# A change to a kernel

A Trainium2 kernel in raw Bass. Each change is traced through the code before it is run; then its result is given, and at the end why.

## The inputs

From the reference program:

~~~python
D_MODEL = 1024
BATCH = 1
SEQ = 512
DEPTH = 2
HEAD_DIM = 64
ROT_DIM = HEAD_DIM // 4
ROPE_THETA = 500000.0
NORM_EPS = 1e-6
Q_BLOCK = 128
D_FF = 2816
SB_HEADS = 4
NSA_HEADS = 8
NSA_GROUPS = 2
NSA_HPG = NSA_HEADS // NSA_GROUPS
NSA_CMP_LEN = 32
NSA_CMP_STRIDE = 16
NSA_CMP_HIDDEN = 2 * HEAD_DIM
NSA_SEL_LEN = 64
NSA_SEL_N = 16
NSA_WINDOW = 512
NSA_FORCED_SCORE = 1.0e4
DSA_HEADS = 4
DSA_IDX_HEADS = 8
DSA_IDX_DIM = 32
DSA_IDX_ROT = DSA_IDX_DIM // 4
DSA_TOPK = 256
SB_W = SB_HEADS * HEAD_DIM
NSA_QW = NSA_HEADS * HEAD_DIM
NSA_KVW = NSA_GROUPS * HEAD_DIM
DSA_QW = DSA_HEADS * HEAD_DIM
IN_WIDTHS = (SB_W, SB_W, SB_W,
             NSA_QW, NSA_KVW, NSA_KVW, NSA_KVW, NSA_KVW, NSA_KVW, NSA_KVW, 3 * NSA_HEADS,
             DSA_QW, HEAD_DIM, HEAD_DIM, DSA_IDX_HEADS * DSA_IDX_DIM, DSA_IDX_DIM, DSA_IDX_HEADS)
D_IN = sum(IN_WIDTHS)
DEPTH_2 = 1
HEADS_PER_GROUP = 8
DILATED_GROUPS = ((128, 1), (512, 4), (2048, 16))
N_GROUPS = len(DILATED_GROUPS)
def setup_inputs(seed=0):
    out = dict(first_inputs(seed))
    for name, value in second_inputs(seed + 1).items():
        if name != "x":
            out[name + "_2"] = value
    return out
def setup_inputs(seed=0):
    import zlib
    import numpy as np
    out = dict(_drawn_inputs(seed))
    spreads = {}
    factors = {'ffn1_norm': 2.922,
     'nsa_q_norm': 8.0,
     'nsa_k_norm': 8.0,
     'dsa_q_norm': 8.0,
     'dsa_k_norm': 8.0,
     'ffn2_norm': 4.012,
     'b_glu_2': 24.033,
     'b_conv_ln_2': 24.805,
     'rel_bias_table_2': 8.0,
     'g_pre_mix_2': 8.0,
     'b_dw_2': 31.689,
     'g_conv_ln_2': 8.0,
     'b_conv_out_2': 37.349,
     'g_post_mix_2': 8.0,
     'g_pre_ffn_2': 7.27,
     'g_post_ffn_2': 8.0}
    for name, (base, spread) in spreads.items():
        noise = np.random.default_rng([zlib.crc32(name.encode()), seed]).standard_normal(out[name].shape)
        drawn = base * np.exp(spread * noise) if base else spread * noise
        out[name] = jnp.asarray(drawn.astype(out[name].dtype))
    for name, factor in factors.items():
        out[name] = (out[name] * factor).astype(out[name].dtype)
    return out
~~~

## The kernel

This version passes the check below. Parts that the changes do not touch are left out, as marked.

~~~python
# ... lines 1 to 4 stand in the diff
from concourse import mybir
P = 128
F32 = mybir.dt.float32
F32R = mybir.dt.float32r
ALU = mybir.AluOpType
ACT = mybir.ActivationFunctionType
AX = mybir.AxisListType
D, S, L = 1024, 512, 2
KD = D // P
TB = S // P
DFF = 2816
FT = DFF // P
# ... lines 17 to 19 left out
UNIT = 8 * P
SLOTS = 4
AHEAD = 3
GATE_UNITS, GATE_SLOTS = 16, 2
FFN_UNITS = 2 * FT + KD * 3
HD, G, SB_H = 64, 2, 4
STRIDE, NC = 16, 32
# ... lines 27 to 39 left out
        self.nc, self.at, self.most = nc, start, start
    def tensor(self, name, cols, dtype=F32):
        t = self.nc.alloc_sbuf_tensor_at(name, [P, cols], dtype, offset=self.at)
        self.at += -(-cols * 4 // 32) * 32
        assert self.at <= 229368, (name, self.at)
        return t
def program(nc, A, out, layers=L, dumps=()):
# ... lines 47 to 54 left out
    w_hi, w_lo = [], []
# ... lines 56 to 64 left out
    val = [fixed.tensor(f"val{i}", S) for i in range(2)]
# ... lines 66 to 79 left out
    rs_full = mix.tensor("rstd_full", S)
    part3 = Place(nc, mix.at)
    o_hi = part3.tensor("o_hi", KD * S, F32R)
    o_lo = part3.tensor("o_lo", KD * S, F32R)
    m_hi = part3.tensor("m_hi", KD * S, F32R)
    m_lo = part3.tensor("m_lo", KD * S, F32R)
# ... lines 86 to 99 left out
    zn = [part1.tensor(f"zn{i}", 512) for i in range(TB)]
# ... lines 101 to 103 left out
    hid = [part1.tensor(f"hid{i}", NC if i < 2 else P) for i in range(4)]
# ... lines 105 to 107 left out
    relu, neg_s, index_s = val, sq, ssq
# ... lines 109 to 118 left out
    cmp_t, gate_z = idle.tensor("cmp_t", 256), idle.tensor("gate_z", S)
# ... lines 120 to 122 left out
    assert tables.at <= heads_at
    cmp_m, top8 = idle.tensor("cmp_m", 16), idle.tensor("top8", 8)
    assert idle.at <= w_idle_at + 2 * (SLOTS - GATE_SLOTS) * UNIT * 4
# ... lines 126 to 133 stand in the diff
    def pe_t(q):
        return gn[:, 1408 + q * STRIDE:1408 + (q + 1) * STRIDE]
# ... lines 136 to 152 left out
    merge = Place(nc, blk.at)
# ... lines 154 to 174 left out
    gates_kept = nc.dram_tensor("gates_kept", (GATE_UNITS, P, S), F32, kind="Internal").ap()
# ... lines 176 to 179 left out
    def tile(t, k, n=S):
        return t[:, k * n:(k + 1) * n]
    bank = [nc.alloc_psum_tensor(f"bank{i}", [P, S], F32) for i in range(8)]
    o_bank = bank[5][:, 256:256 + HD]
    sem = nc.alloc_semaphore
    gains_loaded, consts_loaded = sem("gains_loaded"), sem("constants_loaded")
    loaded = [sem(f"x_loaded{i}") for i in range(4)]
    raw_full = [sem(f"raw_full{s}") for s in range(SLOTS)]
# ... lines 188 to 200 stand in the diff
        s[n] = sem(n)
    nums = [v.num for v in s.values()]
    assert nums == list(range(nums[0], nums[0] + len(nums)))
# ... lines 204 to 213 left out
    def split_hi(act, r, u):
        act.wait_ge(raw_full[u % SLOTS], 16 * (r + u // SLOTS + 1))
        if not isinstance(r, int) or r * SLOTS + u >= SLOTS:
            act.wait_ge(unit_used, SLOTS * r + u - (SLOTS - 1) + 1)
        nc.scalar.activation(w_hi[u % SLOTS][:], raw[u % SLOTS][:], ACT.Copy).then_inc(unit_hi, 1)
# ... lines 219 to 222 left out
    def three(out_ap, w_h, w_l, r_h, r_l, first, last):
        nc.tensor.matmul(out_ap, w_h, r_h, start=first, stop=False)
        nc.tensor.matmul(out_ap, w_h, r_l, start=False, stop=False)
        return nc.tensor.matmul(out_ap, w_l, r_h, start=False, stop=last)
    def unit_product(pe, r, u, dst, hi, lo, k0=0, n=8, first=True, last=True, late=None, each=None):
        pe.wait_ge(unit_lo, SLOTS * r + u + 1)
        for k in range(n):
            w = slice(k * P, (k + 1) * P)
            if late is not None and k == n - 1:
                pe.wait_ge(late, n)
            if each is not None:
                pe.wait_ge(each, k + 1)
            mm = three(dst, w_hi[u % SLOTS][:, w], w_lo[u % SLOTS][:, w], tile(hi, k0 + k), tile(lo, k0 + k),
                       first and k == 0, last and k == n - 1)
        mm.then_inc(unit_used, 1)
# ... lines 238 to 261 left out
    def stats_act(act, use, eps, sums=None):
# ... lines 263 to 273 left out
        nc.scalar.activation(hk, xk, ACT.Copy, scale=gain).then_inc(s["h_hi"], 1)
# ... lines 275 to 278 left out
    def ffn_pe(pe, f, r, post=False):
# ... lines 280 to 306 left out
        rd = r + FT // 2
# ... lines 308 to 316 left out
    def ffn_act(act, f, r, g=None, last=False):
# ... lines 318 to 327 left out
        rd = r + FT // 2
# ... lines 329 to 343 left out
    def ffn_dve(dve, f, r, g=None, last=False):
# ... lines 345 to 349 left out
        dve.sem_inc(s["x_new"], 2)
# ... lines 351 to 358 left out
                        nc.vector.tensor_tensor(silu[t][:], bank[t][:], rs_ffn[:], ALU.mult).then_inc(s["gate"], 1)
# ... lines 360 to 369 left out
        rd = r + FT // 2
# ... lines 371 to 394 left out
    def sum_squares(pool, use=0):
        for m in range(KD):
            pool.wait_ge(s["sq"], KD * use + m + 1)
            pool.wait_ge(s["ssq_add"], (KD + 2) * use + m + 2)
            nc.gpsimd.tensor_tensor(ssq[:], ssq[:], sq[m % 2][:], ALU.add).then_inc(s["ssq_add"], 1)
# ... lines 400 to 402 left out
    def natural_unit(pe, r, u, banks, k0, nk, cols, first, last):
        pe.wait_ge(unit_lo, SLOTS * r + u + 1)
        for k in range(nk):
            w = slice(k * cols, (k + 1) * cols)
            for b in range(TB):
                t = slice((k0 + k) * S + b * P, (k0 + k) * S + (b + 1) * P)
                mm = three(bank[banks[b]][:, 0:cols], h_hi[:, t], h_lo[:, t], w_hi[u % SLOTS][:, w],
                           w_lo[u % SLOTS][:, w], first and k == 0, last and k == nk - 1)
        mm.then_inc(unit_used, 1)
    def transposes(pe, c, b):
        pe.wait_ge(s["roped"], 4 * c + b + 1)
        for j in range(4):
            mm = nc.tensor.transpose(bank[chunk_banks(c)[b]][:, j * P:(j + 1) * P], zn[b][:, j * P:(j + 1) * P], ident)
        mm.then_inc(s["turned"], 1)
    TURN_AFTER = {15: [(0, 0), (0, 1)], 16: [(0, 2)], 17: [(0, 3)], 19: [(1, 0), (1, 1)], 20: [(1, 2)], 21: [(1, 3)],
                  23: [(2, 0), (2, 1)], 24: [(2, 2)], 25: [(2, 3)]}
# ... lines 419 to 426 stand in the diff
            w, h = ((w_h, h_hi), (w_h, h_lo), (w_l, h_hi))[i % 3]
            mm = nc.tensor.matmul(bank[7][:], w[:, k], tile(h, i // 3), start=(i == 0), stop=(i == 23), skip_group_check=True)
        if end == 24:
            mm.then_inc(unit_used, 1)
    def mix1_pe(pe, f, r):
        unit_product(pe, r, 0, bank[0][:], h_hi, h_lo, each=s["h_lo"])
        fence(pe, f)
        sum_pe(pe)
        for u in range(1, 6):
            unit_product(pe, r, u, bank[u][:], h_hi, h_lo)
            if u == 1:
                spread_pe(pe, 0)
        for u in range(6, 24):
            c = (u - 10) // 4 if u < 22 else 3
            j = (u - 10) % 4 if u < 22 else u - 22
            if j == 0:
                if c == -1:
                    pe.wait_ge(s["x_val"], 4)
                elif c == 0:
                    pe.wait_ge(s["sb_out"], 4)
                elif c == 1:
                    pe.wait_ge(s["v_out"], TB)
                elif c == 2:
                    pe.wait_ge(s["t_out"], TB)
                else:
                    pe.wait_ge(s["t_out"], 2 * TB)
# ... lines 453 to 458 left out
        pe.wait_ge(s["x_lo"], 4)
        pe.wait_ge(s["small_out"], TB)
        for u in range(24, 32):
            kv, part = (u - 24) // 4, (u - 24) % 4
# ... lines 463 to 499 left out
        nc.tensor.transpose(bank[5][:, 0:NC], kcn[0:NC, 0:P], ident[0:NC, 0:NC]).then_inc(s["cmp_turned"], 1)
    def mix1_act(act, f, r, l):
# ... lines 502 to 508 left out
        for u in range(32):
# ... lines 510 to 538 left out
            for c in range(3):
                for b, at in enumerate((14, 14, 15, 15)):
                    if u == at + 4 * c:
                        n = norm_heads[c]
                        act.wait_ge(s["head_sum"], 4 * c + b + 1)
                        nc.scalar.activation(hstd[:, b * 8:b * 8 + n], hss[:, b * 8:b * 8 + n], ACT.Sqrt,
                                             bias=eps_col[:, 0:1], scale=1.0 / HD).then_inc(s["head_std"], 1)
            if u == 23:
                act.wait_ge(unit_used, SLOTS * r + u + 1 + 1)
                for b in range(TB):
                    nc.scalar.activation(small[:, b * SMALL:(b + 1) * SMALL], bank[chunk_banks(3)[b]][:, 0:SMALL], ACT.Copy, scale=rstd_col(b)).then_inc(s["small_out"], 1)
            if u == 25:
                act.wait_ge(s["small_out"], TB)
                sm = small[:].rearrange("p (b c) -> p b c", b=TB)
                nc.scalar.activation(sm[:, :, GATE:GATE + 24], sm[:, :, GATE:GATE + 24], ACT.Sigmoid).then_inc(s["gates"], 1)
            if u == 30:
                act.wait_ge(s["cmp_keys"], 1)
                nc.scalar.activation(kcn[0:NC, 0:P], bank[2][0:NC, 0:P], ACT.Copy).then_inc(s["zn"], 1)
            if u == 31:
                act.wait_ge(s["head_sum"], 13)
                nc.scalar.activation(hstd[0:NC, 0:2], hss[0:NC, 0:2], ACT.Sqrt, bias=eps_col[0:NC, 0:1],
                                     scale=1.0 / HD).then_inc(s["head_std"], 1)
            if u in (28, 31):
                kv = 0 if u == 28 else 1
                act.wait_ge(unit_used, SLOTS * r + (28 if kv == 0 else 32) + 1)
                act.wait_ge(s["turned"], 3 * TB)
                for g in range(G):
                    nc.scalar.activation(zn[2 * kv + g][0:NC, 0:P], bank[[6, 7, 0, 1][2 * kv + g]][0:NC, 0:P], ACT.Silu).then_inc(s["hid_n"], 1)
            if u in (29, 31):
                kv = 0 if u == 29 else 1
                act.wait_ge(s["hid_tr"], kv + 1)
                for g in range(G):
                    n = 1 if kv == 0 else 4
                    nc.scalar.activation(hid[2 * kv + g][:, 0:n * NC].rearrange("p (n c) -> p n c", n=n),
                                         bank[5 - kv][:, g * NC:(g + 1) * NC].unsqueeze(1).to_broadcast([P, n, NC]), ACT.Copy).then_inc(s["hid"], 1)
        act.wait_ge(s["vcb_zero"], 1)
        act.wait_ge(s["cmp_mm"], 1)
# ... lines 576 to 581 stand in the diff
    def mix1_dve(dve, f, r):
        fence(dve, f)
        steps = [0]
        def link(ins):
            steps[0] += 1
            ins.then_inc(s["dve_step"], 1)
            dve.wait_ge(s["dve_step"], steps[0])
        stats_dve(dve, 0)
        nc.vector.tensor_copy(rs_full[:], bank[6][:]).then_inc(s["rs_out"], 1)
        dve.wait_ge(s["rs_out"], 1)
        def squares(q, z, rows, n):
            dve.wait_ge(s["zn"], q + 1)
            if q > 0:
                dve.wait_ge(s["head_sum"], q)
                dve.wait_ge(s["roped"], q // 4 * 4)
            link(nc.vector.tensor_tensor(zsq[rows, 0:n * HD], z[rows, 0:n * HD], z[rows, 0:n * HD], ALU.mult))
            b = q % 4 if q < 12 else 0
            nc.vector.tensor_reduce(hss[rows, b * 8:b * 8 + n], zsq[rows, 0:n * HD].rearrange("p (h d) -> p h d", d=HD),
                                    AX.X, ALU.add).then_inc(s["head_sum"], 1)
# ... lines 601 to 621 left out
        for u in range(32):
            if u + AHEAD < 32 + GATE_SLOTS:
                split_lo(dve, r, u + AHEAD)
            if u in (1, 2, 3, 4):
# ... lines 626 to 635 left out
                nc.vector.tensor_tensor(val[q % 2][:].rearrange("p (c l) -> p c l", l=STRIDE),
                                        val[q % 2][:].rearrange("p (c l) -> p c l", l=STRIDE),
                                        pe_t(q).unsqueeze(1).to_broadcast([P, S // STRIDE, STRIDE]), ALU.add).then_inc(s["x_val"], 1)
                dve.wait_ge(s["x_hi"], q + 1)
                nc.vector.tensor_tensor(xc_lo[q][:, 0:S], val[q % 2][:], xc_hi[q][:, 0:S].bitcast(F32),
                                        ALU.subtract).then_inc(s["x_lo"], 1)
            if 2 <= u < 6:
                dve.wait_ge(unit_used, SLOTS * r + u + 1 + 1)
                nc.vector.scalar_tensor_tensor(out=sb_t[:, (u - 2) * S:(u - 1) * S], in0=bank[u][:], scalar=QS if u < 4 else 1.0,
                                               in1=rs_full[:], op0=ALU.mult, op1=ALU.mult).then_inc(s["sb_out"], 1)
            for c in range(3):
                for pair, at in enumerate((14, 15)):
# ... lines 648 to 653 left out
                    for b in blocks:
                        last = normalise(4 * c + b, zn[b], every, n, gn[:, c * 512:c * 512 + n * HD],
                                         cos16[:, b * 16:(b + 1) * 16], sin16[:, b * 16:(b + 1) * 16])
                        if c == 2:
                            link(last)
                            last = rope(zn[b][:, 128:512], every, 12, IDX_D, 4, cos8[:, b * 8:(b + 1) * 8], sin8[:, b * 8:(b + 1) * 8])
                        last.then_inc(s["roped"], 1)
        nc.vector.memset(vc_blk[:], 0.0).then_inc(s["vcb_zero"], 1)
        rows = slice(0, NC)
        squares(12, kcn, rows, 2)
        normalise(12, kcn, rows, 2, gn[0:NC, 1152:1280], cos_c[0:NC, :], sin_c[0:NC, :]).then_inc(s["roped"], 1)
        dve.wait_ge(s["gates"], 1)
        sm = small[:].rearrange("p (b c) -> p b c", b=TB)
        nc.vector.tensor_scalar(sm[:, :, GATE + 24:GATE + 32], sm[:, :, GATE + 24:GATE + 32], float(np.float32(8 ** -0.5)), float(np.float32(32 ** -0.5)), ALU.mult, ALU.mult)
    JOBS, BATCHES = 20, 5
    SLOTS2 = JOBS * TB
    ORDER = (0, 2, 1, 3)
# ... lines 671 to 678 stand in the diff
        if bt < 4:
            c = ORDER[j % 4]
# ... lines 681 to 689 left out
    def tile_of(q):
        n, kb = divmod(q - 5, 4)
        return (n, kb) if 0 <= n < BATCHES * TB and kb <= n // BATCHES else None
    def tile_no(n, kb):
        b, bt = divmod(n, BATCHES)
        return BATCHES * b * (b + 1) // 2 + bt * (b + 1) + kb
    def index_heads(q):
        b, i = divmod(q - 14, JOBS)
# ... lines 698 to 704 left out
        return weighted(q - 1)
# ... lines 706 to 712 stand in the diff
        uses += [("index", *bh) for bh in index_heads(q)]
        if b < TB and at == CMP_SCORES:
            uses += [("compressed", b, g) for g in range(G)]
        if b < TB and at == CMP_TURN:
            uses += [("turned", b, 0)]
        if b < TB and at == CMP_OUT:
# ... lines 719 to 722 left out
    ring_no = {use: k for k, use in enumerate(use for q in range(SLOT_END + 1) for use in ring_uses(q))}
    def ring_bank(use):
        return bank[2 + ring_no[use] % 3]
    def group_no(b, k):
# ... lines 727 to 743 stand in the diff
        return next((e for e in range(1, GATE_UNITS) if gate_end[e] == q), None)
    def gate_hi(act, r, e):
        act.wait_ge(raw_full[e % SLOTS], 16 * (r + e // SLOTS + 1))
        act.wait_ge(unit_used, SLOTS * r + e)
        nc.scalar.activation(w_hi[e % GATE_SLOTS][:], raw[e % SLOTS][:], ACT.Copy).then_inc(unit_hi, 1)
    def gate_lo(dve, r, e):
# ... lines 750 to 763 stand in the diff
        return tile(qk_hi, t) if t < KD else dk_hi[:]
    def mix2_pe(pe, f, r):
# ... lines 766 to 843 left out
        def stick(h, slot):
            half = slice(64 * (h % 2), 64 * (h % 2) + 64)
            if slot in Z_MADE:
                i = Z_MADE.index(slot)
                if i == 0 and h > 0:
                    pe.wait_ge(s["sb_out"], h)
# ... lines 850 to 868 left out
            if slot == PV_SLOT:
# ... lines 870 to 873 left out
                                          sb_z[:, SB_OFF[j]:SB_OFF[j] + n], start=(j == 0), stop=(j == 3))
                mm.then_inc(s["sb_o"], 1)
# ... lines 876 to 882 stand in the diff
                scores(q)
            if gate_piece(q):
                gate_products(pe, r, *gate_piece(q))
# ... lines 886 to 893 left out
            if b < TB and at == CMP_SCORES:
                compressed(b)
            if b < TB and at == CMP_TURN:
                compressed_turn(b)
            if b < TB and at == CMP_OUT:
                compressed_values(b)
            if spread(q):
                spread_weights(*spread(q))
            if b < TB:
# ... lines 903 to 914 stand in the diff
                act.wait_ge(s["sb_e"], h + 1)
                nc.scalar.activation(sb_a[:], sb_a[:], ACT.Ln, bias=one_col).then_inc(s["sb_ln"], 1)
            elif slot == W_SLOT:
                act.wait_ge(s["sb_d"], 3 * (h + 1))
                nc.scalar.activation(sb_z[:], sb_z[:], ACT.Exp).then_inc(s["sb_w"], 1)
            elif slot == OUT_SLOT:
                act.wait_ge(s["sb_o"], h + 1)
                rows = slice(64 * (h % 2), 64 * (h % 2) + 64)
                nc.scalar.activation(o_t[rows, (h // 2) * S:(h // 2 + 1) * S], bank[6][rows, :], ACT.Copy).then_inc(s["sb_out"], 1)
        def arrives(use):
            act.wait_ge(s["ring_in"], ring_no[use] + 1)
            return ring_bank(use)
# ... lines 927 to 937 stand in the diff
                act.wait_ge(s["job_red"], q)
                if (q - 1) % 4 == 0 and n >= 2:
# ... lines 940 to 945 stand in the diff
                if t >= 3:
                    act.wait_ge(s["job_pv"], t - 2)
                nc.scalar.activation(prob_t[t % 3][:], src[:], ACT.Copy).then_inc(s["ring_out"], 1)
# ... lines 949 to 954 left out
            if b < TB and at == CMP_SCORES:
                for g in range(G):
                    src = arrives(("compressed", b, g))
                    if g == 0 and b > 0:
                        act.wait_ge(s["ring_in"], ring_no["turned", b - 1, 0] + 1)
                    nc.scalar.activation(cmp_s[:, g * P:(g + 1) * P], src[:, 0:P], ACT.Copy).then_inc(s["ring_out"], 1)
            if b < TB and at == CMP_TURN:
                src = arrives(("turned", b, 0))
                if b > 0:
                    act.wait_ge(s["ring_in"], ring_no["compressed out", b - 1, 0] + 1)
                nc.scalar.activation(cmp_t[:], src[:, 0:256], ACT.Copy).then_inc(s["ring_out"], 1)
            if b < TB and at == CMP_OUT:
                src = arrives(("compressed out", b, 0))
                nc.scalar.activation(block_of(2, 4, b), src[:].rearrange("p (i t) -> p i t", i=4), ACT.Copy).then_inc(s["ring_out"], 1)
            if spread(q):
# ... lines 970 to 973 left out
                nc.scalar.activation(spread_c[g % 2][:, 0:w], src[:, 0:w], ACT.Copy).then_inc(s["ring_out"], 1)
            if b < TB and at == CMP_EXP:
                act.wait_ge(s["cmp_sub"], b + 1)
                nc.scalar.activation(cmp_p[:], cmp_s[:], ACT.Exp).then_inc(s["cmp_exp"], 1)
            if b < TB:
# ... lines 979 to 990 stand in the diff
                if k == 1:
                    pool.wait_ge(s["merged_o"], g)
                nc.gpsimd.tensor_tensor(block_of(2, 4, b), block_of(2, 4, b), part_o[:].rearrange("p (i t) -> p i t", i=4),
                                        ALU.add).then_inc(s["merged_o"], 1)
    def mix2_dve(dve, f, r):
        fence(dve, f)
        steps = [0]
        def link(ins):
            steps[0] += 1
            ins.then_inc(s["dve_step"], 1)
            dve.wait_ge(s["dve_step"], steps[0])
        sm = small[:].rearrange("p (b c) -> p b c", b=TB)
        def stick(h, slot):
            if slot in Z_READ:
                i = Z_READ.index(slot)
# ... lines 1006 to 1014 left out
            if slot == SP_SLOT:
                dve.wait_ge(s["sb_ln"], h + 1)
                nc.vector.scalar_tensor_tensor(out=sb_a[:], in0=sb_z[:], scalar=0.0, in1=sb_a[:], op0=ALU.max,
                                               op1=ALU.add).then_inc(s["sb_sp"], 1)
# ... lines 1019 to 1048 left out
        def weigh(b, k):
# ... lines 1050 to 1052 left out
            if k < 2:
                link(ins)
                for e in range(2):
                    c4 = coef[:, m + 4 * e:m + 4 * e + 4].rearrange("p (g h) -> p g h", g=G)
                    gates = gate_of(b)[:, 1 + k, :].rearrange("p (g h) -> p g h", g=G)[:, :, 2 * e:2 * e + 2]
                    ins = nc.vector.tensor_tensor(c4, c4, gates, ALU.mult)
            ins.then_inc(s["coef"], 1)
        def merge_out(b, k):
# ... lines 1061 to 1063 left out
            if k < 2:
# ... lines 1065 to 1067 left out
                nc.vector.tensor_tensor(part_o[:], o_bank_of(b, k)[:], spread_c[g % 2][:], ALU.mult).then_inc(s["o_part"], 1)
                dve.wait_ge(s["o_part"], p + 1)
                dve.sem_inc(s["o_out"], 1)
            else:
                nc.vector.tensor_tensor(block_of(6, 2, b), o_bank_of(b, k)[:, 0:256].rearrange("p (i t) -> p i t", i=2),
                                        spread_c[g % 2][:, 0:256].rearrange("p (i t) -> p i t", i=2), ALU.mult).then_inc(s["o_out"], 1)
        def reduce(a):
# ... lines 1075 to 1080 left out
            nc.vector.tensor_tensor_reduce(out=neg_s[a % 2][:, 0:n], in0=bank[a % 2][:, 0:n], in1=mask, scale=-1.0, scalar=3e38,
                                           op0=ALU.add, op1=ALU.min, accum_out=neg_m[:, m:m + 1]).then_inc(s["job_red"], 1)
            if b > 0 and j < 16:
                src = index_s if j == 0 else picked
                if j == 0:
                    dve.wait_ge(s["idx_acc"], 8 * b)
                link(nc.vector.max(top8[:, 0:8], src[:, 0:n]))
# ... lines 1088 to 1094 stand in the diff
        dve.wait_ge(s["split_hi"], 10)
        nc.vector.tensor_tensor(kc_lo[:], kc_t[:], kc_hi[:].bitcast(F32), ALU.subtract).then_inc(s["split_lo"], 1)
        for q in range(SLOT_END + 1):
# ... lines 1098 to 1105 stand in the diff
                weigh(*weighted(q))
            if merged(q):
                merge_out(*merged(q))
            if b < TB and at == CMP_SHIFT:
                compressed_shift(b)
            if b < TB and at == CMP_SCALE:
# ... lines 1112 to 1130 stand in the diff
            if kind == "c":
                if m >= 2:
# ... lines 1133 to 1147 stand in the diff
        rd = r + MERGE_UNITS // SLOTS
        with pe.Fori(0, 2) as i:
# ... lines 1150 to 1175 stand in the diff
            if m + 2 < KD:
                gates_in(m + 2)
        rd = r + MERGE_UNITS // SLOTS
        with act.Fori(0, 2) as i:
            for t in range(4):
                split_hi(act, rd + i, t + AHEAD)
                act.wait_ge(s["x_new"], 4 * i + t + 3)
                act.wait_ge(s["ssq_add"], 4 * i + t + 1)
                a = bass.ds(4 * i * S + t * S, S)
# ... lines 1185 to 1215 stand in the diff
            for t in range(4):
                split_lo(dve, rd + i, t + AHEAD)
                dve.wait_ge(unit_used, SLOTS * (rd + i) + t + 1 + 1)
                a = bass.ds(4 * i * S + t * S, S)
                nc.vector.tensor_tensor(x[:, a], x[:, a], bank[6 + t % 2][:], ALU.add).then_inc(s["x_new"], 1)
                scaled_lo(dve, x[:, a], h_hi[:, a], h_lo[:, a], gains[:, bass.ds(gn_col + 4 * i + t, 1)], 4 * i + t + 1)
    def mix3_pool(pool, f):
        fence(pool, f)
        nc.gpsimd.memset(ssq[:], 0.0).then_inc(s["ssq_add"], 2)
        sum_squares(pool)
# ... lines 1226 to 1235 left out
    def bias_rows_act(act):
        for g in range(NG):
            act.wait_ge(s["bias_mm"], g + 1)
            row = bias_row[0:NH2, g * BW:(g + 1) * BW]
            nc.scalar.activation(row[:, 0:512], bank[2 * g][0:NH2, :], ACT.Copy)
            nc.scalar.activation(row[:, 512:BW], bank[2 * g + 1][0:NH2, 0:P], ACT.Copy).then_inc(s["bias_out_a"], 1)
# ... lines 1242 to 1259 left out
    def blk1_pe(pe, f, r):
# ... lines 1261 to 1281 left out
        def sc(n):
# ... lines 1283 to 1289 left out
            for g, (_, w) in enumerate(spans(b)[0]):
                half, t, q0 = qk_tile(p, h, 2 * g)
# ... lines 1292 to 1321 left out
        def slot(p, t):
# ... lines 1323 to 1346 left out
    def blk1_act(act, f, r):
# ... lines 1348 to 1373 left out
        def slot(p, t):
# ... lines 1375 to 1405 left out
    def blk1_dve(dve, f, r):
# ... lines 1407 to 1420 left out
        at = [0]
# ... lines 1422 to 1457 left out
        def slot(p, t):
# ... lines 1459 to 1551 left out
            nc.scalar.activation(tile(o_hi2, t), bank[t % 2][:], ACT.Copy).then_inc(s["o_hi"], 1)
# ... lines 1553 to 1602 left out
        dve.sem_inc(s["m_val"], 2)
        dve.sem_inc(s["branches"], 1)
        dve.sem_inc(s["x_new"], 2)
        for t in range(4):
            dve.wait_ge(s["o_hi"], t + 1)
            nc.vector.tensor_tensor(tile(o_lo2, t), bank[t % 2][:], tile(o_hi2, t).bitcast(F32), ALU.subtract).then_inc(s["o_lo"], 1)
# ... lines 1609 to 1638 left out
                nc.vector.tensor_tensor(val[t % 2][:], part2_[0][:], part2_[1][:], ALU.add).then_inc(s["m_val"], 1)
                dve.wait_ge(s["m_hi"], 4 * i + t + 1)
                nc.vector.tensor_tensor(m_lo2[:, a], val[t % 2][:], m_hi2[:, a].bitcast(F32), ALU.subtract).then_inc(s["m_lo"], 1)
# ... lines 1642 to 1645 left out
                nc.vector.tensor_copy(y_mix[:, bass.ds(4 * i * S + t * S, S)], bank[6 + t % 2][:]).then_inc(s["x_new"], 1)
# ... lines 1647 to 1680 left out
    with nc.Block() as block:
# ... lines 1682 to 1703 left out
        def _(pe):
            pe.sem_inc(unit_used, 1)
# ... lines 1706 to 1717 left out
        def _(act):
# ... lines 1719 to 1730 left out
                split_hi(act, 0, u)
            with act.Fori(0, L) as l:
# ... lines 1733 to 1740 stand in the diff
            ffn_act(act, F2 + 2, R2 + 22, last=True)
        @block.vector
        def _(dve):
# ... lines 1744 to 1746 left out
            for m in range(KD):
# ... lines 1748 to 1751 left out
                if m >= 1:
# ... lines 1753 to 1755 left out
                    nc.vector.tensor_tensor(ssq[:], ssq[:], sq[m % 2][:], ALU.add).then_inc(s["ssq_add"], 1)
# ... lines 1757 to 1805 left out
def mixer_units(a, l):
    w, parts, at = a["w_in"][l], {}, 0
    for name, width in (("sb_q", 256), ("sb_k", 256), ("sb_v", 256), ("nq", 512), ("nkc", 128), ("nvc", 128),
                        ("nks", 128), ("nvs", 128), ("nkw", 128), ("nvw", 128), ("gate", 24), ("dq", 256),
# ... lines 1810 to 1813 left out
    turned = np.concatenate([parts[n] for n in ("nkc", "nvc", "sb_q", "sb_k")], 1)
    values = np.concatenate([parts[n] for n in ("sb_v", "nvs", "nvw")], 1)
    heads = np.concatenate([nq] + [parts[n] for n in ("nks", "nkw", "dq", "dk", "dk", "iq", "ik", "ik", "ik", "ik")], 1)
    small = np.concatenate([parts[n] for n in ("dv", "dv", "gate", "iw")], 1)
    w1 = a["nsa_cmp_w1"][l].reshape(2, 4, 8, HD, P).transpose(0, 1, 3, 2, 4).reshape(8, HD, UNIT)
    gates = whole_units(a["w_gate"][l]).reshape(3, KD, P, UNIT)
    heads_b = a["w_br_b"][l].reshape(2, 4, HD, D).transpose(1, 0, 2, 3).reshape(512, D)
    branches = whole_units(np.concatenate([a["w_br_a"][l], heads_b, a["w_br_c"][l]], 0))
    merge = [gates[2, :1]]
    for m in range(KD):
        merge += [gates[2, m + 1:m + 2], branches[m:m + 1]]
    return [whole_units(turned), natural_units(values), natural_units(heads), small_units(small),
            np.concatenate([w1, w1], 1), gates[:2].transpose(1, 0, 2, 3).reshape(2 * KD, P, UNIT), np.concatenate(merge),
            whole_units(a["w_out"][l])]
def block2_units(a):
    w = a["w_in_2"][0]
# ... lines 1830 to 1836 left out
    merge = np.stack([whole_units(ga), whole_units(gc), whole_units(a["w_conv_out_2"][0])], 1).reshape(-1, P, UNIT)
    return [natural_units(v), glu, qk, ao, merge, whole_units(a["w_mix_out_2"][0])]
# ... lines 1839 to 1906 left out
~~~

## The check

Each version is built for the chip and then run in the instruction-level simulator with its race detector on. The run must end, and the outputs must be finite and agree with the reference within bounds. A version can fail by a data race, a semaphore race, a deadlock, NaN or inf, wrong values, a read of memory that it has not written, or a refusal by the build. The simulator fills memory that was never written with NaN and refuses most reads of bytes that still belong to an earlier tile. The race detector takes semaphore waits and drains, with what follows from them, as order. Queue order serves between TensorE's matmuls and transposes, except in the row-tile case below; on another engine it does not order a compute instruction's write after an earlier compute instruction's read, whatever the distance. It also counts as data races, when nothing orders them, two engines on one PSUM bank and 32-partition quadrant, reads included; two matmuls from different row tiles of one tiling mode into one bank and quadrant; and two Pool instructions in which different Q7 cores both read or both write the same 16 partitions, the cores being counted from each operand's start partition. A wait on an engine's compute instruction covers its earlier compute instructions. Most reads of SBUF or PSUM bytes last written under another tensor's name are refused, padding included.

## Change 1, to the kernel above

~~~diff
--- before.py
+++ after.py
@@ -1,4 +1,5 @@
 import math
+import itertools
 from contextlib import ExitStack
 import numpy as np
 import concourse.bass as bass
@@ -126,8 +127,8 @@
     cmp_s = part2.tensor("cmp_s", 256)
     cmp_p = cmp_s
     sig_ab = [part3.tensor(f"sig_ab{i}", 2 * S) for i in range(2)]
-    sig_c = [part3.tensor(f"sig_c{i}", S) for i in range(2)]
-    part = [silu_tile for silu_tile in (part3.tensor(f"part{i}", S) for i in range(3))]
+    sig_c = [part3.tensor(f"sig_c{i}", S) for i in range(3)]
+    part = [silu_tile for silu_tile in (part3.tensor(f"part{i}", S) for i in range(2))]
     norm_heads = (8, 8, 2)
     def w2(kv):
         return gn[:, 1280 + kv * HD:1280 + (kv + 1) * HD]
@@ -188,13 +189,14 @@
     unit_hi, unit_lo, unit_used = sem("unit_hi_done"), sem("unit_lo_done"), sem("unit_used")
     arrived, released = sem("arrived"), sem("released")
     passed = sem("passed")
+    gate_sent = sem("gate_sent")
     stored, x_final, x_final_pool = sem("stored"), sem("x_final"), sem("x_final_pool")
     bias_made, bias_stored = sem("bias_made"), sem("bias_stored")
     bias_in = [sem(f"bias_in{i}") for i in range(2)]
     s = {}
     for n in ("gains_in bias_tab_in bias_mm bias_out_a bias_out_v glu qk_out o_out conv job_parts mean centred c_norm c_val c_hi c_lo ya_out x_post y_norm "
               "sq_summed stat_sum stat_std stat_rs stat_diag rstd h_f32 h_hi h_lo "
-              "dve_step x_val x_hi x_lo pad sb_out v_out t_out turned roped small_out hid cmp_mm cmp_keys cmp_turned mixer_in zn head_sum head_std gates vcb_zero x_sent x_back gate_z gate_sent sig_in0 sig_in1 "
+              "dve_step x_val x_hi x_lo pad sb_out v_out t_out turned roped small_out hid cmp_mm cmp_keys cmp_turned mixer_in zn head_sum head_std gates vcb_zero x_sent x_back gate_z ab_scaled sig_in0 sig_in1 "
               "job_red job_sc job_exp job_tr job_pv pt_out ring_in ring_out o_part gate up sig_ab rs_out hid_n hid_tr split_hi split_lo coef cmp_scaled sb_z sb_sp sb_c sb_w sb_o sb_d sb_zm sb_abs sb_e sb_ln idx_acc "
               "cmp_exp cmp_sub merged_o o_hi o_lo o_tr sig branches part_sum m_val m_hi m_lo "
               "silu prod act_hi act_lo x_new sq zeroed ssq_add").split():
@@ -419,8 +421,8 @@
     def gate_products(pe, r, e, first, end):
         if first == 0:
             pe.wait_ge(unit_lo, SLOTS * r + e + 1)
-        if first == 0 and e > 0:
-            pe.wait_ge(s["gate_z"], e)
+        if first == 0 and e > 1:
+            pe.wait_ge(s["gate_z"], e - 1)
         w_h, w_l = w_hi[e % GATE_SLOTS], w_lo[e % GATE_SLOTS]
         for i in range(first, end):
             k = slice(i // 3 * P, (i // 3 + 1) * P)
@@ -576,6 +578,8 @@
         for h in range(4):
             rows = slice(32 * h, 32 * h + 32)
             nc.scalar.activation(vc_blk[rows, h * P:(h + 1) * P], bank[3][rows, 0:P], ACT.Copy)
+        act.wait_ge(unit_used, SLOTS * (r + 8) + 2)
+        nc.scalar.activation(gate_z[:], bank[7][:], ACT.Copy)
         act.wait_ge(s["cmp_turned"], 1)
         nc.scalar.activation(kc_t[:], bank[5][:, 0:NC], ACT.Copy)
         act.wait_ge(s["x_sent"], 16)
@@ -671,8 +675,8 @@
     QK_ORDER = (4, 0, 1, 2, 3, 5, 6, 7, 8)
     SB_OFF = {0: 0, 1: 512, 3: 896, 2: 1024}
     STICK_BLOCKS = ((0,), (1, 3), (2,))
-    Z_MADE, Z_READ, SUM_MADE, SUM_READ = (0, 2, 4), (1, 3, 5), (10, 12, 14), (11, 13, 15)
-    EXP_SLOT, LN_SLOT, SP_SLOT, W_SLOT, PV_SLOT, OUT_SLOT = 6, 7, 9, 16, 17, 19
+    Z_MADE, Z_READ, SUM_MADE, SUM_READ = (0, 2, 4), (1, 3, 5), (11, 13, 15), (12, 14, 16)
+    EXP_SLOT, LN_SLOT, SP_SLOT, W_SLOT, PV_SLOT, OUT_SLOT = 6, 8, 10, 17, 19, 19
     def job(a):
         b, j = divmod(a, JOBS)
         bt = j // 4
@@ -706,7 +710,7 @@
     def merged(q):
         return next((g for g in GROUPS if q == 4 * last_batch(*g) + 5 + g[0] + LAG + 1), None)
     SLOT_END = 4 * last_batch(TB - 1, 2) + 5 + TB - 1 + LAG + 1
-    CMP_SCORES, CMP_SHIFT, CMP_EXP, CMP_SCALE, CMP_TURN, CMP_OUT = 2, 4, 6, 8, 10, 12
+    CMP_SCORES, CMP_SHIFT, CMP_EXP, CMP_SCALE, CMP_TURN, CMP_OUT = 3, 5, 7, 9, 10, 12
     def ring_uses(q):
         b, at = divmod(q, JOBS)
         uses = [("turn", *tile_of(q))] if tile_of(q) else []
@@ -727,17 +731,24 @@
         return 3 * b + k
     def o_bank_of(b, k):
         return bank[5]
-    GATE_PLAN = [(1, 0, 2)] + [(e, 2 + 3 * (e - 2), 3) for e in range(2, 8)] + [(e, 20 + 4 * (e - 8), 4) for e in range(8, 13)]
-    GATE_PLAN += [(13, 40, 7), (14, 47, 7), (15, 54, 6), (16, 62, 16)]
-    GATE_FROM = {1: 12}
-    GATE_TO = {16: 16}
-    gate_end = {0: -1, **{e: q + n - 1 for e, q, n in GATE_PLAN}}
+    GATE_FILL = ((8, 4, 8, 6, 10, 10, 12, 2, 12, 10, 2, 0, 8, 4, 9, 3, 9, 7, 8, 0),
+                 (8, 10, 4, 2, 10, 10, 4, 8, 8, 8, 5, 0, 4, 3, 6, 1, 4, 1, 6, 0),
+                 (4, 9, 2, 2, 1, 9, 9, 6, 8, 6, 5, 0, 4, 0, 1, 0, 2, 0, 6, 0),
+                 (3, 5, 1, 0, 5, 2, 9, 5, 5, 5, 0, 0, 1, 0, 5, 2, 5, 5, 1, 0))
+    GATE_FIRST = 12
+    gate_pieces, gate_end, at = {}, {0: -1}, 24 + GATE_FIRST
+    for q, n in enumerate(itertools.chain(*GATE_FILL)):
+        if n:
+            e, i = divmod(at, 24)
+            assert i + n <= 24
+            gate_pieces[q] = (e, i, i + n)
+            if i + n == 24:
+                gate_end[e] = q
+            at += n
+    GATE_LAST = at % 24
+    assert at // 24 == GATE_UNITS
     def gate_piece(q):
-        for e, q0, n in GATE_PLAN:
-            if q0 <= q < q0 + n:
-                a, z = GATE_FROM.get(e, 0), GATE_TO.get(e, 24)
-                return e, a + (z - a) * (q - q0) // n, a + (z - a) * (q - q0 + 1) // n
-        return None
+        return gate_pieces.get(q)
     def gate_split_at(q, late):
         return next((e for e in range(2, GATE_UNITS + 2) if q == gate_end[e - 2] + 1 + late), None)
     def gate_ended(q):
@@ -750,14 +761,10 @@
         dve.wait_ge(unit_hi, SLOTS * r + e + 1)
         nc.vector.tensor_tensor(w_lo[e % GATE_SLOTS][:], raw[e % SLOTS][:], w_hi[e % GATE_SLOTS][:].bitcast(F32),
                                 ALU.subtract).then_inc(unit_lo, 1)
-    def gate_out(dve, r, e):
-        dve.wait_ge(unit_used, SLOTS * r + e + 2)
-        if e > 0:
-            dve.wait_ge(s["gate_sent"], 16 * e)
-        nc.vector.tensor_tensor(gate_z[:], bank[7][:], rs_full[:], ALU.mult).then_inc(s["gate_z"], 1)
-    def gate_send(act, e):
-        act.wait_ge(s["gate_z"], e + 1)
-        act.dma_start(gates_kept[e], gate_z[:]).then_inc(s["gate_sent"], 16)
+    def gate_copy(act, r, e, sent):
+        act.wait_ge(unit_used, SLOTS * r + e + 2)
+        act.wait_ge(gate_sent, sent + 16 * e)
+        nc.scalar.activation(gate_z[:], bank[7][:], ACT.Copy).then_inc(s["gate_z"], 1)
     def qk_hi_at(half, cols):
         return qk_hi[half, cols] if cols.start < KD * S else dk_hi[half, cols.start - KD * S:cols.stop - KD * S]
     def qk_hi_tile(t):
@@ -876,7 +883,7 @@
         def opens_group(q):
             t = tile_of(q - LAG)
             return t is not None and t[1] == 0 and t[0] % BATCHES in (0, 2, 4)
-        gate_products(pe, r, 1, 0, GATE_FROM[1])
+        gate_products(pe, r, 1, 0, GATE_FIRST)
         for q in range(SLOT_END + 1):
             b, at = divmod(q, JOBS)
             if q < SLOTS2:
@@ -903,12 +910,14 @@
                 stick(b, at)
     def block_of(t, count, b):
         return o_t[:, t * S:(t + count) * S].rearrange("p (i t) -> p i t", i=count)[:, :, b * P:(b + 1) * P]
-    def mix2_act(act, f, r):
+    def mix2_act(act, f, r, l):
         fence(act, f)
+        nc.scalar.preload_act_table_set("natural_log_exp_and_others")
         def stick(h, slot):
             if slot == EXP_SLOT:
                 act.wait_ge(s["sb_zm"], 3 * (h + 1))
                 nc.scalar.activation(sb_a[:], sb_z[:], ACT.Abs).then_inc(s["sb_abs"], 1)
+            elif slot == EXP_SLOT + 1:
                 act.wait_ge(s["sb_abs"], h + 1)
                 nc.scalar.activation(sb_a[:], sb_a[:], ACT.Exp, scale=-1.0).then_inc(s["sb_e"], 1)
             elif slot == LN_SLOT:
@@ -927,11 +936,8 @@
         for i, t in enumerate(QK_ORDER):
             nc.scalar.activation(qk_hi_tile(t), tile(heads_t, t), ACT.Copy).then_inc(s["split_hi"], 1)
         nc.scalar.activation(kc_hi[:], kc_t[:], ACT.Copy).then_inc(s["split_hi"], 1)
-        gate_send(act, 0)
         for q in range(SLOT_END + 1):
             b, at = divmod(q, JOBS)
-            if gate_ended(q - 2):
-                gate_send(act, gate_ended(q - 2))
             if 1 <= q <= SLOTS2:
                 eb, bt, c, *_ = job(q - 1)
                 m, n, w = place(eb, bt, c), (q - 1) // 4, (eb + 1) * P
@@ -940,6 +946,8 @@
                     act.wait_ge(s["ring_in"], ring_no["turn", n - 2, (n - 2) // BATCHES] + 1)
                 nc.scalar.activation(prob[n % 2][:, c * S:c * S + w], neg_s[(q - 1) % 2][:, 0:w], ACT.Exp, scale=-1.0,
                                      bias=neg_m[:, m:m + 1], accum_out=den[:, m:m + 1]).then_inc(s["job_exp"], 1)
+            if gate_ended(q):
+                gate_copy(act, r, gate_ended(q), 16 * GATE_UNITS * l)
             if tile_of(q):
                 t = tile_no(*tile_of(q))
                 src = arrives(("turn", *tile_of(q)))
@@ -979,12 +987,16 @@
                 stick(b, at)
             if gate_split_at(q, 0):
                 gate_hi(act, r, gate_split_at(q, 0))
-        act.wait_ge(s["gate_sent"], 16 * GATE_UNITS)
     def mix2_pool(pool, f, l):
         fence(pool, f)
+        pool.dma_start(gates_kept[0], gate_z[:]).then_inc(gate_sent, 16)
         bias_copies_pool(pool, l)
-        for b in range(TB):
-            for k in range(2):
+        for q in range(SLOT_END + 1):
+            if gate_ended(q):
+                pool.wait_ge(s["gate_z"], gate_ended(q))
+                pool.dma_start(gates_kept[gate_ended(q)], gate_z[:]).then_inc(gate_sent, 16)
+            if merged(q) and merged(q)[1] < 2:
+                b, k = merged(q)
                 g = 2 * b + k
                 pool.wait_ge(s["ring_out"], ring_no["compressed out", b, 0] + 1)
                 pool.wait_ge(s["o_part"], g + 1)
@@ -1088,7 +1100,6 @@
                 link(nc.vector.match_replace(picked[:, 0:n], top8[:, 0:8], src[:, 0:n], -3e38))
                 if j == 15:
                     link(nc.vector.tensor_scalar(mask_k[:, 0:n], picked[:, 0:n], -2e38, NEG, ALU.is_gt, ALU.mult))
-        gate_out(dve, r, 0)
         for i, t in enumerate(QK_ORDER):
             dve.wait_ge(s["split_hi"], i + 1)
             nc.vector.tensor_tensor(tile(qk_lo, t), tile(heads_t, t), qk_hi_tile(t).bitcast(F32), ALU.subtract).then_inc(s["split_lo"], 1)
@@ -1098,8 +1109,8 @@
             b, at = divmod(q, JOBS)
             if q < SLOTS2:
                 reduce(q)
-            if gate_ended(q - 1):
-                gate_out(dve, r, gate_ended(q - 1))
+            if gate_split_at(q, 1):
+                gate_lo(dve, r, gate_split_at(q, 1))
             for bh in index_heads(q - 1):
                 index_sum(*bh)
             if weighted(q):
@@ -1112,19 +1123,19 @@
                 compressed_scale(b)
             if b < TB:
                 stick(b, at)
-            if gate_split_at(q, 1):
-                gate_lo(dve, r, gate_split_at(q, 1))
     MERGE_UNITS = 2 * KD
     def c_unit(m):
-        return 2 * m - 1 if m else 0
+        return m if m < 2 else 2 * m - 2
     def br_unit(m):
-        return 2 * m + 2 if m < KD - 1 else MERGE_UNITS - 1
+        return 2 * m + 3 if m < KD - 2 else MERGE_UNITS - KD + m
     MERGE_ORDER = {c_unit(m): ("c", m) for m in range(KD)}
     MERGE_ORDER.update({br_unit(m): ("branch", m) for m in range(KD)})
+    def branch_bank(m, br):
+        return bank[((3, 4, 5), (1, 2, 6))[m % 2][br]]
     def c_bank(m):
         return bank[(7, 0)[m % 2]]
     def mix3_pe(pe, f, r):
-        gate_products(pe, r - GATE_UNITS // SLOTS, GATE_UNITS, GATE_TO[GATE_UNITS], 24)
+        gate_products(pe, r - GATE_UNITS // SLOTS, GATE_UNITS, GATE_LAST, 24)
         fence(pe, f)
         for u in range(1, MERGE_UNITS):
             kind, m = MERGE_ORDER[u]
@@ -1133,15 +1144,15 @@
                     pe.wait_ge(s["gate"], m - 1)
                 unit_product(pe, r, u, c_bank(m)[:], h_hi, h_lo)
                 continue
-            if m > 0:
-                pe.wait_ge(s["branches"], m)
-            else:
+            if m == 0:
                 pe.wait_ge(s["o_lo"], KD)
+            if m >= 2:
+                pe.wait_ge(s["branches"], m - 1)
             pe.wait_ge(unit_lo, SLOTS * r + u + 1)
             for k in range(KD):
                 br = 0 if k < 2 else 1 if k < 6 else 2
                 w = slice(k * P, (k + 1) * P)
-                mm = three(bank[3 + br][:], w_hi[u % SLOTS][:, w], w_lo[u % SLOTS][:, w], tile(o_hi, k), tile(o_lo, k),
+                mm = three(branch_bank(m, br)[:], w_hi[u % SLOTS][:, w], w_lo[u % SLOTS][:, w], tile(o_hi, k), tile(o_lo, k),
                            k in (0, 2, 6), k in (1, 5, 7))
             mm.then_inc(unit_used, 1)
         pe.wait_ge(s["m_lo"], KD - 1)
@@ -1150,26 +1161,27 @@
             for t in range(4):
                 pe.wait_ge(s["x_new"], 4 * i + t + 1)
                 unit_product(pe, rd + i, t, bank[6 + t % 2][:], m_hi, m_lo, late=s["m_lo"])
-    def mix3_act(act, f, r, gn_col):
+    def mix3_act(act, f, r, gn_col, l):
         def gates_in(m):
             act.dma_start(sig_ab[m % 2][:].rearrange("p (e t) -> p e t", e=2),
                           gates_kept[2 * m:2 * m + 2].rearrange("e p t -> p e t")).then_inc(s[f"sig_in{m % 2}"], 16)
         fence(act, f)
+        act.wait_ge(gate_sent, 16 * GATE_UNITS * l + 16 * GATE_UNITS)
         gates_in(0)
         gates_in(1)
         act.dma_start(x[:], x_kept).then_inc(s["x_back"], 16)
         for t in range(KD):
             nc.scalar.activation(tile(o_hi, t), tile(o_t, t), ACT.Copy).then_inc(s["o_hi"], 1)
-            if t == 3:
+            if t == 1:
                 split_hi(act, r, GATE_SLOTS)
         for u in range(MERGE_UNITS):
             kind, m = MERGE_ORDER[u]
             split_hi(act, r, u + AHEAD)
             if kind == "c":
                 act.wait_ge(s["gate"], m + 1)
-                nc.scalar.activation(sig_c[m % 2][:], sig_c[m % 2][:], ACT.Sigmoid).then_inc(s["sig"], 1)
+                nc.scalar.activation(sig_c[m % 3][:], sig_c[m % 3][:], ACT.Sigmoid).then_inc(s["sig"], 1)
                 continue
-            act.wait_ge(s[f"sig_in{m % 2}"], 16 * (m // 2 + 1))
+            act.wait_ge(s["ab_scaled"], m + 1)
             nc.scalar.activation(sig_ab[m % 2][:], sig_ab[m % 2][:], ACT.Sigmoid).then_inc(s["sig_ab"], 1)
             act.wait_ge(s["m_val"], m + 1)
             nc.scalar.activation(tile(m_hi, m), val[0][:], ACT.Copy).then_inc(s["m_hi"], 1)
@@ -1185,31 +1197,39 @@
                 nc.scalar.activation(sq[t % 2][:], x[:, a], ACT.Square).then_inc(s["sq"], 1)
                 scaled_hi(act, x[:, a], h_hi[:, a], gains[:, bass.ds(gn_col + 4 * i + t, 1)])
     def mix3_dve(dve, f, r, gn_col):
+        def scale_ab(m):
+            dve.wait_ge(s[f"sig_in{m % 2}"], 16 * (m // 2 + 1))
+            ab = sig_ab[m % 2][:].rearrange("p (e t) -> p e t", e=2)
+            nc.vector.tensor_tensor(ab, ab, rs_full[:].unsqueeze(1).to_broadcast([P, 2, S]), ALU.mult).then_inc(s["ab_scaled"], 1)
         fence(dve, f)
         dve.sem_inc(s["x_new"], 2)
         for t in range(KD):
             dve.wait_ge(s["o_hi"], t + 1)
             nc.vector.tensor_tensor(tile(o_lo, t), tile(o_t, t), tile(o_hi, t).bitcast(F32), ALU.subtract).then_inc(s["o_lo"], 1)
-            if t == 4:
+            if t == 1:
                 split_lo(dve, r, GATE_SLOTS)
         for u in range(MERGE_UNITS):
             kind, m = MERGE_ORDER[u]
             split_lo(dve, r, u + AHEAD)
             dve.wait_ge(unit_used, SLOTS * r + u + 1 + 1)
             if kind == "c":
-                nc.vector.tensor_tensor(sig_c[m % 2][:], c_bank(m)[:], rs_full[:], ALU.mult).then_inc(s["gate"], 1)
+                if m == 2:
+                    scale_ab(0)
+                nc.vector.tensor_tensor(sig_c[m % 3][:], c_bank(m)[:], rs_full[:], ALU.mult).then_inc(s["gate"], 1)
                 continue
             dve.wait_ge(s["sig"], m + 1)
             dve.wait_ge(s["sig_ab"], m + 1)
-            nc.vector.tensor_tensor(part[0][:], sig_ab[m % 2][:, 0:S], bank[3][:], ALU.mult)
-            nc.vector.tensor_tensor(part[1][:], sig_ab[m % 2][:, S:2 * S], bank[4][:], ALU.mult)
-            nc.vector.tensor_tensor(part[2][:], sig_c[m % 2][:], bank[5][:], ALU.mult).then_inc(s["branches"], 1)
+            nc.vector.tensor_tensor(part[0][:], sig_ab[m % 2][:, 0:S], branch_bank(m, 0)[:], ALU.mult)
+            nc.vector.tensor_tensor(part[1][:], sig_ab[m % 2][:, S:2 * S], branch_bank(m, 1)[:], ALU.mult)
+            nc.vector.tensor_tensor(sig_c[m % 3][:], sig_c[m % 3][:], branch_bank(m, 2)[:], ALU.mult).then_inc(s["branches"], 1)
             dve.wait_ge(s["branches"], m + 1)
             nc.vector.tensor_tensor(part[0][:], part[0][:], part[1][:], ALU.add).then_inc(s["part_sum"], 1)
             dve.wait_ge(s["part_sum"], m + 1)
-            nc.vector.tensor_tensor(val[0][:], part[0][:], part[2][:], ALU.add).then_inc(s["m_val"], 1)
+            nc.vector.tensor_tensor(val[0][:], part[0][:], sig_c[m % 3][:], ALU.add).then_inc(s["m_val"], 1)
             dve.wait_ge(s["m_hi"], m + 1)
             nc.vector.tensor_tensor(tile(m_lo, m), val[0][:], tile(m_hi, m).bitcast(F32), ALU.subtract).then_inc(s["m_lo"], 1)
+            if m + 1 < KD:
+                scale_ab(m + 1)
         rd = r + MERGE_UNITS // SLOTS
         dve.wait_ge(s["x_back"], 16)
         with dve.Fori(0, 2) as i:
@@ -1733,8 +1753,8 @@
                 r, f = l * PER_LAYER, l * PHASES
                 ffn_act(act, f, r, 3 * KD * l + KD)
                 mix1_act(act, f + 1, r + 17, l)
-                mix2_act(act, f + 2, r + 25)
-                mix3_act(act, f + 3, r + 29, 3 * KD * l + 2 * KD)
+                mix2_act(act, f + 2, r + 25, l)
+                mix3_act(act, f + 3, r + 29, 3 * KD * l + 2 * KD, l)
                 ffn_act(act, f + 4, r + 35, 3 * KD * l + 3 * KD)
             blk1_act(act, F2, R2)
             blk2_act(act, F2 + 1, R2 + 13)
~~~

### Trace

1. The hunks in order.
- Import of `itertools`.
- `sig_c` goes from 2 to 3 tiles and `part` from 3 to 2, equal bytes.
- Semaphore `gate_sent` moves out of the group `s`; `ab_scaled` enters it.
- `gate_products`: the wait becomes `gate_z >= e - 1` for e > 1.
- `mix1_act`: copies bank 7 to `gate_z` for gate 0.
- Stick slots and CMP slots move.
- `GATE_PLAN` becomes `GATE_FILL`; `GATE_FIRST` is 12.
- `gate_out`/`gate_send` (DVE, ACT DMA) become `gate_copy` (ACT) plus Pool DMAs.
- `mix2_act`: table preload, Abs and Exp in separate slots.
- `mix2_dve`: `gate_lo` earlier in the slot.
- Merge: new `c_unit`/`br_unit`; `branch_bank` alternates banks 3,4,5 and 1,2,6.
- mix3: `scale_ab` applies `rs_full`; slot-2 splits move to t == 1; the third product is written in place in `sig_c`.

2. `GATE_FILL`: does every piece stay inside its unit? `at` starts at 36. q0 takes 8 (unit 1, 12..20), q1 takes 4, so gate_end[1]=1. Unit 2 is 8+6+10, end q4. Unit 3 is 10+12+2, end q7. Unit 4 ends at q10, 5 at q15, 6 at q18, 7 at q23, 8 at q26, 9 at q29, 10 at q37, 11 at q44, 12 at q47, 13 at q54, 14 at q65, 15 at q69. The last seven pieces, 1+5+2+5+5+1 after the zeros, bring `at` from 384 to 403. 403 // 24 = 16, so the assertion holds, with `GATE_LAST` = 19. (The last nonzero pieces number six, not seven; the sum is 19 all the same.)

3. Are the splits in time? Unit 2: `gate_hi` at q0, `gate_lo` at q1, PE starts at q2. Unit 3: q2, q3, then PE at q5. Unit 12: q38, q39, then q45. Unit 16: gate_end[14]=65, so q66, q67, then q72. Unit 17 goes at q70 and q71. `gate_lo` waits only for `unit_hi`, so no cycle arises.

4. Bank 7 handover in mix2. PE starts e=2 after `gate_z >= 1`, the copy of gate 1; e=16 after 15, the copy of gate 15. Gates 1 to 15 give exactly 15 increments. Gate 0's copy carries no increment and e=1 has no gate_z wait, so that pair rests on the phase fence. The definition of `fence` and the place of gate 0's products are left out; nothing is guessed about them.

5. `gate_z` reuse and `gate_sent`. Copy e waits `sent + 16 * e`, e completed sends out of 0..e-1; Pool sends e after `gate_z >= e`. In layer l the base is 256·l, and 16 sends add 256, which `mix3_act` awaits before `gates_in`. Each send is thus complete before the next copy starts, and waiting on a full completion is the ordering the Trainium skill's DMA page gives. The semaphore is cumulative and not in `s`. `gate_z` lies in the idle half of the weight slots; the mix1 copy waits `SLOTS * (r + 8) + 2`, which covers PE's units 30 and 31, the last to read slots 2 and 3.

6. Could Pool's loop lock? At each q it sends a finished gate, then merges. A merge at q needs the DVE and ACT work of that q, which depends on gates that ended by then, all sent earlier in Pool's order. No cycle appears.

7. Sticks: Abs at slot 6, Exp at 7 waiting `sb_abs`, Ln at 8 waiting `sb_e`, DVE at 10 waiting `sb_ln`. PV and OUT share slot 19, but on PE and ACT, joined by `sb_o`; the next head's first Z waits `sb_out >= h`. These hold on the printed lines.

8. Merge order in numbers. `c_unit`: 0,1,2,4,6,8,10,12. `br_unit`: 3,5,7,9,11,13,14,15. All 16 units are covered once. Does the weight stream follow? The host has `merge = [gates[2, :1]]` and then `merge += [gates[2, m + 1:m + 2], branches[m:m + 1]]`: c0, c1, br0, c2, br1, c3, ... The former formulas (2m-1, 2m+2) matched that exactly. Now unit 2 is treated as c2 while the host puts branch 0 there, and unit 3 as branch 0 while the host puts c2 there. No hunk touches `mixer_units`. The loader's lines are left out; unless it reorders, units 2 to 13 take swapped weights and the outputs are wrong by far.

9. Waits in mix3. c2 waits `gate >= 1`; DVE's c0 supplies it. DVE at u=2 runs `scale_ab(0)` after `sig_in0`, ACT at u=3 waits `ab_scaled >= 1`. After branch 0 comes `scale_ab(1)`; `gates_in(2)` is issued by ACT after `m_val >= 1`, past the products' reads of `sig_ab[0]`. br2 at u=7 waits `branches >= 1`, guarding banks 3,4,5; br7 waits 6, guarding 1,2,6. `sig_c` has three tiles: c3 rewrites tile 0 at u=4, after branch 0 at u=3, and its own wait on `part_sum` and `m_hi` puts the reading add first. No deadlock is seen.

10. What follows br7 on PE? `branch_bank(7, 2)` is `(1, 2, 6)[2]`, bank 6. Next comes `pe.wait_ge(s["m_lo"], KD - 1)`, which is 7, met by m=6. Then at i=0, t=0: `pe.wait_ge(s["x_new"], 4 * i + t + 1)`, which is 1, met in advance by `dve.sem_inc(s["x_new"], 2)`. `unit_product(pe, rd + i, t, bank[6 + t % 2][:], ...)` writes bank 6 from k=0. Its `unit_lo` wait is for merge unit 16, which DVE split at u=13. `late=s["m_lo"]` waits for 8 only at k=7.

11. Does anything hold k=0 behind DVE's read of bank 6 for m=7? That read is `nc.vector.tensor_tensor(sig_c[m % 3][:], sig_c[m % 3][:], branch_bank(m, 2)[:], ...)`, and its increments are `branches` 8, then `m_lo` 8. PE awaits only `m_lo` 7 there, `branches` 6 before. So the first seven k-steps overwrite bank 6 with no order against the read. In the old version branch 7 used banks 3,4,5, so the early start was harmless. The Trainium skill's PSUM page makes simultaneous access of two engines to a bank and quadrant a collision, and the matmul also destroys the branch product.

12. Weighing: two faults. The bank 6 overlap is unordered on every schedule, in the first layer, and the race detector meets it during the run; the stale host order shows only when values are compared at the end. The forecast is a data race on bank 6 between PE's out-projection and DVE's last branch product, with wrong values as the second choice.

Verdict before the run: it fails with a data race (chance of passing: 3 in 100).

### Result

The version failed with a data race.

~~~text
PsumBankConflict: PSUM bank conflict (core 0): DVE READ(bank6) and the earlier PE WRITE(bank6) both use PSUM bank 6, partitions 0-31, and nothing orders them: the earlier instruction is PE instruction #4301 and engine DVE is only synchronized with PE instructions through #4285.
Prior Instruction I-4242 :  PE Matmult out=[dt.float32@bank6_set:[[512, 128], [1, 512]]] in=[dt.float32r@m_hi_82_set+2560:[[4096, 128], [1, 512]], dt.float32r@unit_hi0_56_set+640:[[1024, 128], [1, 128]]] start_tensor_calc=False stop_tensor_calc=False tile_size=(128, 128) tile_position=(0, 0) 
Current Instruction I-13247 : DVE TensorTensor out=[dt.float32@sig_c1_138_set:[[512, 128], [1, 512]]] in=[dt.float32@sig_c1_138_set:[[512, 128], [1, 512]], dt.float32@bank6_set:[[512, 128], [1, 512]]] op=AluOpType.mult  update:S[branches]++1
~~~

## Trying a fix

Step 11 holds: DVE's read into `sig_c1` is m=7 (7 % 3), and PE #4301 on `m_hi`+2560 is out-projection k=5; DVE's sync stops at PE #4285. Swapping bank parity retains the early start. Step 8's stale host order needs c2 before branch 0, likewise onward.

~~~diff
--- before.py
+++ after.py
@@ -1132,5 +1132,5 @@
     MERGE_ORDER.update({br_unit(m): ("branch", m) for m in range(KD)})
     def branch_bank(m, br):
-        return bank[((3, 4, 5), (1, 2, 6))[m % 2][br]]
+        return bank[((1, 2, 6), (3, 4, 5))[m % 2][br]]
     def c_bank(m):
         return bank[(7, 0)[m % 2]]
@@ -1840,7 +1840,7 @@
     heads_b = a["w_br_b"][l].reshape(2, 4, HD, D).transpose(1, 0, 2, 3).reshape(512, D)
     branches = whole_units(np.concatenate([a["w_br_a"][l], heads_b, a["w_br_c"][l]], 0))
-    merge = [gates[2, :1]]
+    merge = [gates[2, :2]]
     for m in range(KD):
-        merge += [gates[2, m + 1:m + 2], branches[m:m + 1]]
+        merge += [gates[2, m + 2:m + 3], branches[m:m + 1]]
     return [whole_units(turned), natural_units(values), natural_units(heads), small_units(small),
             np.concatenate([w1, w1], 1), gates[:2].transpose(1, 0, 2, 3).reshape(2 * KD, P, UNIT), np.concatenate(merge),
~~~

Branch 7 now uses banks 3, 4 and 5; bank 6's last branch is 6, whose read precedes the `m_lo` value 7 that PE awaits. The host emits c0, c1, c2, br0 up to c7, br5, br6, br7, still 16 units. Branch 0 meets banks 1, 2 and 6 earlier, after `o_lo` reaches 8. The remaining risks are a left-out loader and layer two, so a pass is expected. Chance of passing: 88 in 100.

The patched version passed the check.

The pass confirms that exchanging the two bank triples closes the race in the simulator (the patched version was not run on a chip). It cures the fault, adds no wait, and keeps the alternating banks and the early start. By the printed lines, waiting for `branches` to reach `KD` before the out-projection would also order that read first, giving up the start ahead of the last branch product (not run). Neither hunk was run alone, and the host hunk rests on a left-out loader reading in list order.

## Why change 1 failed

The deciding rule is in the check and on the Trainium skill's PSUM page: two engines may not share a bank and quadrant unordered. Before the change, branch 7 used banks 3, 4 and 5. That page reports PSUM_COLLISION and wrong reads, and k = 0 can overwrite the product before DVE reads it, so on a chip the outputs could be wrong (not run). The second rule: host units follow the order in which `c_unit` and `br_unit` number them.

The trace in hindsight. Steps 10 and 11 decided it: the last branch's bank, and waits that stop one branch short of it. They hold.

In step 2 the gate ends, the 403 and the remainder 19 recount; its "last seven pieces" are six, as it says itself. The swapped units 2 to 13 of step 8 recount too.

The first result settles bank 6. It says nothing of the swapped weights, since that run stopped earlier; the patched version lists the units as `c_unit` and `br_unit` number them, and its values agree.

Step 4 rested on the left-out `fence` and step 8 on the left-out loader. The pass of the patched version clears the gate, stick and semaphore doubts only in the simulator.

To carry over. When a change moves results to other PSUM banks, find each bank's last access in one phase and the first access to it by another engine in the next, and check that a wait orders the two. With a counted wait, see whether the count covers the last iteration or only the one before it.
